# A change to a kernel

A Trainium2 kernel in Tile. Each change is traced through the code before it is run; then its result is given, and at the end why.

## The inputs

From the reference program:

~~~python
D_MODEL = 1024
BATCH = 1
SEQ = 512
DEPTH = 1
HEAD_DIM = 64
NA_HEADS = 8
NB_HEADS = 8
NB_KV_HEADS = 2
GRID_W = 64
NA_KH_MAX = 8
NA_KW = 16
WIN = 128
BLOCK = 128
ROPE_THETA = 10000.0
D_FF = 2816
EPS = 1e-6
WIDTH_A = NA_HEADS * HEAD_DIM
WIDTH_BQ = NB_HEADS * HEAD_DIM
WIDTH_BKV = NB_KV_HEADS * HEAD_DIM
D_IN = 3 * WIDTH_A + WIDTH_BQ + 2 * WIDTH_BKV + 2 * D_MODEL
SPLITS = (WIDTH_A, 2 * WIDTH_A, 3 * WIDTH_A,
          3 * WIDTH_A + WIDTH_BQ,
          3 * WIDTH_A + WIDTH_BQ + WIDTH_BKV,
          3 * WIDTH_A + WIDTH_BQ + 2 * WIDTH_BKV,
          3 * WIDTH_A + WIDTH_BQ + 2 * WIDTH_BKV + D_MODEL)
DEPTH_2 = 2
N_MIXERS = 2
CONV_K = 4
M_INNER = 2 * D_MODEL
M_HEADS = 4
M_DV = M_INNER // M_HEADS
M_DK = M_DV // 2
M_CHUNK = 64
R_WIDTH = 3 * D_MODEL // 2
R_BLOCKS = 8
R_BS = R_WIDTH // R_BLOCKS
LRU_C = 8.0
N_A = (DEPTH_2 + 1) // 2
N_B = DEPTH_2 // 2
_drawn_inputs = setup_inputs
def setup_inputs(seed=0):
    out = dict(first_inputs(seed))
    for name, value in second_inputs(seed + 1).items():
        if name != "x":
            out[name + "_2"] = value
    return out
def setup_inputs(seed=0):
    import zlib
    import numpy as np
    out = dict(_drawn_inputs(seed))
    spreads = {}
    factors = {'ffn1_norm': 3.975,
     'mix_norm': 8.0,
     'na_rpb': 5.038,
     'sink_logit': 8.0,
     'ffn2_norm': 4.755,
     'm_conv_b_2': 3.162,
     'm_b_i_2': 64.0,
     'm_skip_2': 3.59,
     'r_b_a_2': 55.734,
     'r_b_x_2': 29.102,
     'm_norm_w_2': 3.101}
    for name, (base, spread) in spreads.items():
        noise = np.random.default_rng([zlib.crc32(name.encode()), seed]).standard_normal(out[name].shape)
        drawn = base * np.exp(spread * noise) if base else spread * noise
        out[name] = __import__('jax').numpy.asarray(drawn.astype(out[name].dtype))
    for name, factor in factors.items():
        out[name] = (out[name] * factor).astype(out[name].dtype)
    return out
~~~

## The kernel

This version passes the check below. Parts that the changes do not touch are left out, as marked.

~~~python
from contextlib import ExitStack
import concourse.bass as bass
import concourse.tile as tile
from concourse import mybir
from concourse.masks import make_identity
from concourse._compat import with_exitstack
F32 = mybir.dt.float32
F32R = mybir.dt.float32r
AF = mybir.ActivationFunctionType
ALU = mybir.AluOpType
PSUM = bass.MemoryType.PSUM
P = 128
T = 512
D = 1024
KD = D // P
FF = 2816
KF = FF // P
EPS = 1e-6
NEG = -1e30
BIG = 3e38
WU = 1024
BOOST = 75
EVAC = 100
VEC = {}
_n = 0
for _name, _w in (
    ("g1", 8), ("gm", 8), ("g2", 8), ("gf", 8), ("l0", 8), ("l1", 8), ("fin", 8),
    ("mcw", 64), ("mcb", 16), ("mnw", 16), ("msk", 16),
    ("rcw", 48), ("rcb", 12), ("rba", 12), ("rbx", 12), ("lam", 12),
    ("sink", 8), ("bi", 1), ("bf", 1),
):
    VEC[_name] = (_n, _w)
    _n += _w
NVEC = _n
PAD = 414
@with_exitstack
def kernel_body(ctx: ExitStack, tc: tile.TileContext, a, out):
    nc = tc.nc
    V, S, G, PE = nc.vector, nc.scalar, nc.gpsimd, nc.tensor
    cp = ctx.enter_context(tc.tile_pool(name="cp", bufs=1))
    op = ctx.enter_context(tc.tile_pool(name="op", bufs=1))
    ap = ctx.enter_context(tc.tile_pool(name="ap", bufs=62))
    wp = ctx.enter_context(tc.tile_pool(name="wp", bufs=5))
    sp = ctx.enter_context(tc.tile_pool(name="sp", bufs=32))
    hp = ctx.enter_context(tc.tile_pool(name="hp", bufs=KD))
    rp = ctx.enter_context(tc.tile_pool(name="rp", bufs=2))
    vp = ctx.enter_context(tc.tile_pool(name="vp", bufs=5))
    dp = ctx.enter_context(tc.tile_pool(name="dp", bufs=12, space=bass.MemoryType.DRAM))
    pp = ctx.enter_context(tc.tile_pool(name="pp", bufs=4, space=PSUM))
    qp = ctx.enter_context(tc.tile_pool(name="qp", bufs=4, space=PSUM))
    def act_tile(dt=F32):
        return ap.tile([P, T], dt, tag="act", name="act")
    def bank():
        return pp.tile([P, T], F32, tag="bank", name="bank")
    def ctile(dt=F32):
        return ap.tile([P, T], dt, tag="act", name="chain")
    def cbank():
        return qp.tile([P, T], F32, tag="cbank", name="cbank")
    def small(n):
        return sp.tile([P, 16], F32, tag="small", name="small")[:, :n]
    def f(t):
        return t.bitcast(F32)
    vec = cp.tile([P, NVEC + PAD], F32, tag="vec", name="vec")
    S.dma_start(vec[:, :NVEC], a["vec"])
    def vc(name, i=0, n=None):
        o, w = VEC[name]
        return vec[:, o + i : o + i + (1 if n is None else n)]
    ident = cp.tile([P, P], F32, tag="ident", name="ident")
    make_identity(nc, ident)
    ones = op.tile([P, T], F32, tag="ones", name="ones")
    V.memset(ones, 1.0)
    warm = cp.tile([P, 1], F32, tag="warm", name="warm")
    S.activation(warm, ones[:, :1], AF.Silu)
    mhalf = cp.tile([P, 16], F32, tag="mhalf", name="mhalf")
    G.memset(mhalf, -0.5)
    def wload(src, cols=WU, adding=False):
        with tc.high_priority(offset=BOOST * (2 if adding else 1)):
            raw = wp.tile([P, WU], F32, tag="raw", name="raw", bufs=4)
            nc.sync.dma_start(raw[:, :cols], src)
            hi = wp.tile([P, WU], F32R, tag="hi", name="hi")
            S.copy(hi[:, :cols], raw[:, :cols])
            lo = wp.tile([P, WU], F32R, tag="lo", name="lo")
            if adding:
                S.activation(lo[:, :cols], f(hi[:, :cols]), AF.Copy, scale=-1.0)
                G.dma_start(lo[:, :cols], src, accum_op=ALU.add)
                return hi, lo
            V.tensor_tensor(lo[:, :cols], raw[:, :cols], f(hi[:, :cols]), op=ALU.subtract)
        return hi, lo
    with tc.high_priority(offset=1000):
        first = [wload(a["gu1"][0])]
    h = []
    for k in range(KD):
        t = hp.tile([P, T], F32, tag="h", name="h")
        with tc.high_priority(offset=1000):
            nc.sync.dma_start(t, a["xT"][k * P : (k + 1) * P, :])
        h.append(t)
    def mm3(ps, st, mv, start, stop):
        PE.matmul(ps, st[0], mv[0], start=start, stop=False)
        PE.matmul(ps, st[0], mv[1], start=False, stop=False)
        PE.matmul(ps, st[1], mv[0], start=False, stop=stop)
    def cut(pair, sl):
        return pair[0][:, sl], pair[1][:, sl]
    def split(x, mk=act_tile):
        hi = mk(F32R)
        S.copy(hi, x)
        lo = mk(F32R)
        V.tensor_tensor(lo, x, f(hi), op=ALU.subtract)
        return hi, lo
    def rowcol(t):
        return t.rearrange("p (r c) -> p r c", c=64)
    def colrow(t):
        return t.rearrange("p (c r) -> p r c", r=8)
    def operand(x, gain, perm=False):
        xs = []
        for k in range(KD):
            hi, lo = act_tile(F32R), act_tile(F32R)
            xi, hv, lv = (rowcol(x[k]), colrow(hi), colrow(lo)) if perm else (x[k], hi, lo)
            with tc.high_priority(offset=200):
                S.activation(hv, xi, AF.Copy, scale=gain[:, k : k + 1])
                V.scalar_tensor_tensor(lv, xi, gain[:, k : k + 1], f(hv), op0=ALU.mult, op1=ALU.subtract)
            xs.append((hi, lo))
        return xs
    def group(w, xs, ps=None, start=True, stop=True, base=0):
        if ps is None:
            ps = bank()
        n = len(xs)
        for k in range(n):
            c = (base + k) * P
            mm3(ps, cut(w, slice(c, c + P)), xs[k], start and k == 0, stop and k == n - 1)
        return ps
# ... lines 131 to 145 left out
        ps = cbank()
# ... lines 147 to 152 left out
    def rstd(ms):
        rs = small(4)
        V.tensor_scalar(rs, ms, 1.0 / D, EPS, op0=ALU.mult, op1=ALU.add)
        G.tensor_tensor(rs, rs, mhalf[:, :4], op=ALU.pow)
        return rs
    def rows(rs):
        ps = cbank()
        for b in range(4):
            PE.transpose(ps[:, b * P : (b + 1) * P], rs[:, b : b + 1].to_broadcast([P, P]), ident)
        rb = rp.tile([P, T], F32, tag="rb", name="rb")
        V.tensor_copy(rb, ps)
        return rb
    def opening(make, x, perm=False):
        gs = [make(0), make(1)]
        rs = rstd(sumsq(x, perm))
        gs.append(make(2))
        rb = rows(rs)
        gs.append(make(3))
        return gs, rs, rb
    def silu2(ps, rb):
        g = act_tile()
        with tc.high_priority(offset=EVAC):
            V.tensor_tensor(g, ps, rb, op=ALU.mult)
        S.activation(g, g, AF.Silu)
        return g
    def raw_load(parts, adds):
        raw = wp.tile([P, WU], F32, tag="raw", name="raw", bufs=4)
        c = 0
        for src in parts:
            n = src.shape[-1]
            nc.sync.dma_start(raw[:, c : c + n], src)
            c += n
        if adds is not None:
            G.dma_start(raw.rearrange("p (r c) -> p r c", r=2), adds.unsqueeze(1).to_broadcast([P, 2, T]),
                        accum_op=ALU.add)
        return raw
    def wsplit(raw):
        hi = wp.tile([P, WU], F32R, tag="hi", name="hi")
        S.copy(hi, raw)
        lo = wp.tile([P, WU], F32R, tag="lo", name="lo")
        V.tensor_tensor(lo, raw, f(hi), op=ALU.subtract)
        return hi, lo
    class Pair:
        def __init__(self, top, low, wide=False):
            self.top, self.low, self.w, self.wide = top, low, {}, wide
        def load(self):
            top, low = self.top, self.low
            with tc.high_priority(offset=BOOST):
                self.r2 = raw_load([low[:, T:], top[:, :T]], low[:, :T])
                self.r1 = raw_load([top], None)
        def halves(self, raw, one, two):
            hl = wsplit(raw)
            self.w[one], self.w[two] = cut(hl, slice(0, T)), cut(hl, slice(T, WU))
        def first(self):
            with tc.high_priority(offset=BOOST):
                self.halves(self.r1, "a11", "a12")
                self.halves(self.r2, "s1", "s3")
        def sums(self):
            r1, r2 = self.r1, self.r2
            with tc.high_priority(offset=BOOST):
                V.tensor_tensor(r2[:, :T], r2[:, :T], r1[:, :T], op=ALU.add)
                V.tensor_tensor(r2[:, T:], r2[:, :T], r1[:, T:], op=ALU.add)
                self.halves(r2, "s2", "s4")
        def last(self):
            with tc.high_priority(offset=BOOST):
                if self.wide:
                    t = wp.tile([P, WU], F32, tag="raw", name="raw", bufs=4)
                    hi, lo = (wp.tile([P, WU], F32R, tag=n, name=n) for n in ("hi", "lo"))
                else:
                    t, hi, lo = (vp.tile([P, T + 32], dt, tag="v", name="v") for dt in (F32, F32R, F32R))
                nc.sync.dma_start(t[:, :T], self.low[:, T:])
                S.copy(hi[:, :T], t[:, :T])
                V.tensor_tensor(lo[:, :T], t[:, :T], f(hi[:, :T]), op=ALU.subtract)
            self.w["a22"] = cut((hi, lo), slice(0, T))
    HT = T // 2
    L, R = slice(0, HT), slice(HT, T)
    def xhalves(x, gain, rb):
        b = {n: [] for n in ("b11", "b21", "b22", "t1", "t2", "t3", "t4")}
        def step(k):
            xn = []
            for i in (k, k + 4):
                t = act_tile()
                V.scalar_tensor_tensor(t, x[i], gain[:, i : i + 1], rb, op0=ALU.mult, op1=ALU.mult)
                xn.append(t)
            one, two = xn
            b1 = act_tile(F32R)
            S.copy(b1[:, L], one[:, L])
            V.tensor_tensor(b1[:, R], one[:, L], f(b1[:, L]), op=ALU.subtract)
            b["b11"].append((b1[:, L], b1[:, R]))
            b2 = split(two)
            b["b21"].append(cut(b2, L))
            b["b22"].append(cut(b2, R))
            t12, t34 = ctile(), ctile()
            V.tensor_tensor(t12[:, L], one[:, L], one[:, R], op=ALU.subtract)
            V.scalar_tensor_tensor(t12[:, R], t12[:, L], -1.0, two[:, R], op0=ALU.mult, op1=ALU.subtract)
            V.tensor_tensor(t34[:, L], two[:, R], one[:, R], op=ALU.subtract)
            V.scalar_tensor_tensor(t34[:, R], t12[:, R], -1.0, two[:, L], op0=ALU.mult, op1=ALU.subtract)
            for t, n in ((t12, ("t1", "t2")), (t34, ("t3", "t4"))):
                pr = split(t, ctile)
                b[n[0]].append(cut(pr, L))
                b[n[1]].append(cut(pr, R))
        return b, step
    def product(ps, w, xk):
        for k in range(4):
            mm3(ps, cut(w, slice(k * P, k * P + P)), xk[k], k == 0, k == 3)
    def quarters(t):
        return t.rearrange("p (r c) -> p r c", c=HT)
    def twice(t):
        return t.unsqueeze(1).to_broadcast([P, 2, HT])
    def pair_products(pair, b, nxt, between):
        w = pair.w
        if nxt:
            nxt.load()
        m = bank()
        product(m[:, L], w["a11"], b["b11"])
        p1 = ctile()
        with tc.high_priority(offset=EVAC):
            S.copy(p1[:, L], m[:, L])
        c1, c2 = cbank(), cbank()
        product(c1[:, L], w["a12"], b["b21"])
        if nxt:
            nxt.first()
        between(0)
        product(c2[:, L], w["s1"], b["t1"])
        product(c2[:, R], w["s3"], b["t3"])
        product(c1[:, R], w["s2"], b["t2"])
        one, two, v = act_tile(), act_tile(), act_tile()
        with tc.high_priority(offset=EVAC):
            V.tensor_tensor(quarters(one), quarters(c1), twice(p1[:, L]), op=ALU.add)
            V.tensor_tensor(quarters(v), quarters(c2), twice(one[:, R]), op=ALU.add)
            V.scalar_tensor_tensor(two[:, R], c2[:, R], 1.0, v[:, L], op0=ALU.mult, op1=ALU.add)
        between(1)
        c3 = bank()
        product(c3[:, L], w["s4"], b["b22"])
        if nxt:
            nxt.sums()
        product(c3[:, R], w["a22"], b["t4"])
        if nxt:
            nxt.last()
        with tc.high_priority(offset=EVAC):
            V.tensor_tensor(one[:, R], c3[:, L], v[:, L], op=ALU.add)
            V.tensor_tensor(two[:, L], c3[:, R], v[:, R], op=ALU.add)
        return one, two
    def hidden(pair, b, nxt, between):
        g, u = pair_products(pair, b, nxt, between)
        S.activation(g, g, AF.Silu)
        V.scalar_tensor_tensor(u, u, -1.0, g, op0=ALU.mult, op1=ALU.mult)
        return split(u)
    def ffn(x, gain, gu, dn, pre=None):
        xs = operand(x, gain)
        pre = pre or [wload(gu[0])]
        ws = pre
        pre, _, rb = opening(lambda n: group(ws[n] if n < len(ws) else wload(gu[n]), xs, (bank if n < 2 else cbank)()), x)
        def plain(j):
            pg, pu = pre[2 * j : 2 * j + 2] if j < 2 else [group(wload(gu[2 * j + i]), xs) for i in range(2)]
            s = silu2(pg, rb)
            u = act_tile()
            with tc.high_priority(offset=EVAC):
                V.tensor_tensor(u, pu, rb, op=ALU.mult)
            V.tensor_tensor(u, u, s, op=ALU.mult)
            return split(u)
        def down(o, w, base, us):
            ps = group(w, us, base=base)
            with tc.high_priority(offset=EVAC):
                V.scalar_tensor_tensor(x[o], ps, 0.5, x[o], op0=ALU.mult, op1=ALU.add)
        def down_two(o, k0):
            c = slice(k0 * P, k0 * P + T)
            with tc.high_priority(offset=BOOST):
                raw = raw_load([dn[o][:, c], dn[o + 1][:, c]], None)
                return wsplit(raw)
        b, step = xhalves(x, gain, rb)
        pr = [plain(0), plain(1)]
        for k in range(4):
            step(k)
        pr += [plain(2), plain(3)]
        def down_job(j):
            if j >= 20:
                return lambda i: None
            o, got, us = 2 * (j % 4), [], old
            def step(i):
                if i < 0:
                    got.append(down_two(o, 4 * (j // 4 - 1)))
                else:
                    down(o + i, got[0], 4 * i, us)
            return step
        cur = Pair(gu[8], gu[9])
# ... lines 339 to 355 left out
    def mixer(x):
        xs = operand(x, vc("gm", 0, 8), perm=True)
        win = a["win"]
        pre, rs, rb = opening(lambda n: group(wload(win[4 * (n % 2) + n // 2]), xs, (bank if n < 2 else cbank)()), x, True)
        def q_group(i):
            ps = pre[2 * i] if i < 2 else group(wload(win[i]), xs)
            t = act_tile()
            with tc.high_priority(offset=EVAC):
                V.scalar_tensor_tensor(t, ps, 0.125, rb, op0=ALU.mult, op1=ALU.mult)
            return t
        def k_group(i):
            ps = pre[2 * i + 1] if i < 2 else group(wload(win[4 + i]), xs)
            t = act_tile()
            with tc.high_priority(offset=EVAC):
                V.tensor_tensor(t, ps, rb, op=ALU.mult)
            return t
        def v_groups():
            vps = [bank() for _ in range(4)]
            for kk in range(4):
                w = wload(win[8 + kk])
                for b in range(4):
                    for j in range(2):
                        k = 2 * kk + j
                        mm3(vps[b], cut(xs[k], slice(b * P, b * P + P)), cut(w, slice(j * T, (j + 1) * T)),
                            k == 0, k == KD - 1)
            for b in range(4):
                t = vp.tile([P, T + 32], F32, tag="v", name="v")
                with tc.high_priority(offset=EVAC):
                    S.activation(t[:, :T], vps[b], AF.Copy, scale=rs[:, b : b + 1])
                va.append(t)
        rope_t = {}
        def rope_tables():
            for i in range(2):
                t = act_tile()
                S.dma_start(t, a["rope"][i])
                rope_t[i] = t
        def rope(ps, scale):
            t = act_tile()
            with tc.high_priority(offset=EVAC):
                V.scalar_tensor_tensor(rowcol(t), colrow(ps), scale, colrow(rb), op0=ALU.mult, op1=ALU.mult)
            r = act_tile()
            for q in range(4):
                s = q ^ 1
                nc.sync.dma_start(r[32 * q : 32 * q + 32, :], t[32 * s : 32 * s + 32, :])
            V.tensor_tensor(t, t, rope_t[0], op=ALU.mult)
            V.tensor_tensor(r, r, rope_t[1], op=ALU.mult)
            V.tensor_tensor(t, t, r, op=ALU.add)
            return t
        def kb_group():
            rope_tables()
            bk.append(rope(group(wload(win[16]), xs), 1.0))
        def qb_group(i):
            bq.append(rope(group(wload(win[12 + i]), xs), 0.125))
        def vb_group():
            ps = group(wload(win[17]), xs)
            t = act_tile()
            with tc.high_priority(offset=EVAC):
                V.tensor_tensor(rowcol(t), colrow(ps), colrow(rb), op=ALU.mult)
            pv = bank()
            for b in range(4):
                PE.transpose(pv[:, b * P : (b + 1) * P], t[:, b * P : (b + 1) * P], ident)
            vb = act_tile()
            S.copy(vb, pv)
            bv.append(vb)
        def gate(i):
            ps = group(wload(win[i]), xs)
            g = act_tile()
            with tc.high_priority(offset=EVAC):
                V.tensor_tensor(g, ps, rb, op=ALU.mult)
            S.activation(g, g, AF.Tanh, scale=0.5)
            return g
        def branch(br, o2, gts, y):
            w = wload(br[o2])
            for j in range(2):
                ps = group(w, y, base=4 * j)
                g = gts[2 * o2 + j]
                with tc.high_priority(offset=EVAC):
                    V.scalar_tensor_tensor(g, g, 1.0, ps, op0=ALU.add, op1=ALU.mult)
        def softmax(ps, n, e, bt, nm, sm, i, init):
            sx = ctile()
            V.tensor_tensor_reduce(sx[:, :n], ps, bt, scale=-1.0, scalar=init, op0=ALU.add, op1=ALU.min,
                                   accum_out=nm[:, i : i + 1])
            S.activation(e, sx[:, :n], AF.Exp, bias=nm[:, i : i + 1], scale=-1.0, accum_out=sm[:, i : i + 1])
        qc, kc, va, bk, bq, bv, ga, gb, ya, yb = ([] for _ in range(10))
        bias = {}
        def bias_tile(i):
            if i not in bias:
                bias[i] = ctile()
                S.dma_start(bias[i], a["bias"][i])
        def na_scores(i, hf):
# ... lines 446 to 502 left out
        def gqa_consts():
            m = ctile()
            G.memset(m[:, :384], 0.0)
            G.affine_select(m[:, 0:128], m[:, 0:128], pattern=[[1, 128]], compare_op=ALU.is_ge, fill=NEG,
                            base=0, channel_multiplier=-1)
            G.affine_select(m[:, 256:384], m[:, 256:384], pattern=[[-1, 128]], compare_op=ALU.is_ge, fill=NEG,
                            base=0, channel_multiplier=1)
            mask.append(m)
            t = cp.tile([P, 8], F32, tag="nsink", name="nsink")
            V.tensor_scalar(t, vc("sink", 0, 8), -1.0, None, op0=ALU.mult)
            nsink.append(t)
# ... lines 514 to 556 left out
        def gqa_out(nb, po):
            if not yb:
                yb.extend((act_tile(F32R), act_tile(F32R)) for _ in range(4))
            for i in range(4):
                hv, lv = (colrow(z)[:, 2 * nb : 2 * nb + 2, :] for z in yb[i])
                pi = rowcol(po)[:, 2 * i : 2 * i + 2, :]
                S.copy(hv, pi)
                V.tensor_tensor(lv, pi, f(hv), op=ALU.subtract)
        def add_gate(lst, i):
            lst.append(gate(i))
# ... lines 567 to 578 left out
        def fills(n=1):
            for _ in range(n):
                if fill:
                    fill.pop()()
        its = [(i, hf) for i in range(4) for hf in range(2)]
# ... lines 584 to 617 left out
    mixer(h)
    ffn(h, vc("g2", 0, 8), a["gu2"], a["dn2"])
    def mlstm(x):
        g0 = small(8)
        V.tensor_tensor(g0, vc("gf", 0, 8), vc("l0", 0, 8), op=ALU.mult)
        xs = operand(x, g0)
        with tc.high_priority(offset=BOOST):
            raw = wp.tile([P, WU], F32, tag="raw", name="raw", bufs=4)
            nc.sync.dma_start(raw, a["mif"])
            wf = wp.tile([P, WU], F32R, tag="hi", name="hi")
            S.copy(wf, raw)
            w2, r2 = (z.rearrange("p (k m) -> p k m", m=P)[:, :, 64:] for z in (wf, raw))
            V.tensor_tensor(w2, r2, f(w2), op=ALU.subtract)
        psf = cbank()
        for k in range(KD):
            for i in range(2):
                PE.matmul(psf, wf[:, k * P : (k + 1) * P], xs[k][i], start=k + i == 0, stop=k + i == KD)
        pre = [group(wload(a["mh"][0][0]), xs)]
        s1 = sumsq(x)
        s2 = sumsq(x, gain=vc("gf", 0, 8))
        pre += [group(wload(a["mh"][0][j]), xs) for j in (1, 2)]
        rs1 = rstd(s1)
        ms = small(4)
        V.tensor_tensor(ms, rs1, rs1, op=ALU.mult)
        V.tensor_tensor(ms, ms, s2, op=ALU.mult)
        rs = rstd(ms)
        V.tensor_tensor(rs, rs, rs1, op=ALU.mult)
        rsh = small(4)
        V.tensor_scalar(rsh, rs, 0.5, None, op0=ALU.mult)
        rb = rows(rs)
        neg = cp.tile([P, 64], F32, tag="neg", name="neg")
        V.tensor_scalar(neg, vc("mcw", 0, 64), -1.0, None, op0=ALU.mult)
        nwh = cp.tile([P, 16], F32, tag="nwh", name="nwh")
        V.tensor_copy(nwh, vc("mnw", 0, 16))
        skq = cp.tile([P, 16], F32, tag="skq", name="skq")
        V.tensor_copy(skq, vc("msk", 0, 16))
        R = slice(0, 4)
        gT, em, cT = (cp.tile([P, 16], F32, tag=n, name=n) for n in ("gT", "em", "cT"))
        def row():
            return ctile()[R, :]
        def row_sum(ps):
            t = ctile()
            S.copy(t[0:64, :], ps[64:128, :])
            V.tensor_tensor(t[0:64, :], ps[0:64, :], t[0:64, :], op=ALU.add)
            return t
        def gate_rows():
            it, ft = row(), row()
            pf = row_sum(psf)
            V.tensor_tensor(it, pf[0:4, :], rb[0:4, :], op=ALU.mult)
            V.tensor_scalar(it, it, vc("bi")[R], None, op0=ALU.add)
            V.tensor_tensor(ft, pf[32:36, :], rb[32:36, :], op=ALU.mult)
            V.tensor_scalar(ft, ft, vc("bf")[R], None, op0=ALU.add)
            ps = cbank()
            for b in range(4):
                PE.transpose(ps[:, 4 * b : 4 * b + 4], ft[:, b * P : (b + 1) * P], ident[R, R])
            fT, t = small(16), small(16)
            V.tensor_copy(fT, ps[:, :16])
            V.scalar_tensor_tensor(t, fT, -1.0, fT, op0=ALU.mult, op1=ALU.max)
            S.activation(t, t, AF.Exp, scale=-1.0)
            l = log1p(t, lambda: small(16))
            V.scalar_tensor_tensor(fT, fT, 0.0, l, op0=ALU.min, op1=ALU.subtract)
            ps = cbank()
            for b in range(4):
                PE.transpose(ps[R, b * P : (b + 1) * P], fT[:, 4 * b : 4 * b + 4], ident)
            ct, gt, cm = row(), row(), row()
            V.tensor_tensor_scan(ct, ones[R, :], ps[R, :], 0.0, op0=ALU.mult, op1=ALU.add)
            V.tensor_tensor(gt, it, ct, op=ALU.subtract)
            V.tensor_tensor_scan(cm, ones[R, :], gt, 0.0, op0=ALU.mult, op1=ALU.max)
            V.tensor_tensor(ct, ct, cm, op=ALU.add)
            ps = cbank()
            for i, t in enumerate((gt, ct, cm)):
                for b in range(4):
                    c = 16 * i + 4 * b
                    PE.transpose(ps[:, c : c + 4], t[:, b * P : (b + 1) * P], ident[R, R])
            V.tensor_copy(gT, ps[:, 0:16])
            S.activation(em, ps[:, 16:32], AF.Exp, scale=-1.0)
            V.tensor_copy(cT, ps[:, 32:48])
        def residual():
            rb1 = rows(rs1)
            for k in range(KD):
                V.scalar_tensor_tensor(x[k], x[k], vc("gf", k), rb1, op0=ALU.mult, op1=ALU.mult)
        st = [dict() for _ in range(4)]
        b, step = xhalves(x, g0, rb)
        def pair_of(n, hd, j):
            m = hd + 1 if n == "x" else hd
            c = j + (4 if n == "z" else 0)
            return Pair(a["mh"][m][c], a["mh"][m][c + 1], True)
        def pair_run(jobs):
            cur = pair_of(*jobs[0])
            cur.load()
            cur.first()
            cur.sums()
            cur.last()
            for i, (n, hd, j) in enumerate(jobs):
                if n is None:
                    hd()
                    continue
                more = [q for q in jobs[i + 1 :] if q[0]]
                nxt = pair_of(*more[0]) if more else None
                one, two = pair_products(cur, b, nxt, lambda i: None)
                cur = nxt
                if n == "z":
                    S.activation(one, one, AF.Silu)
                    S.activation(two, two, AF.Silu, scale=-1.0)
                    st[hd].setdefault("z2", []).extend((one, two))
                else:
                    s_ = st[hd + 1]
                    for t, sign in ((one, 1), (two, -1)):
                        hi, lo = act_tile(F32R), act_tile(F32R)
                        S.activation(hi, t, AF.Copy, scale=float(sign))
                        if sign > 0:
                            V.tensor_tensor(lo, t, f(hi), op=ALU.subtract)
                        else:
                            V.scalar_tensor_tensor(lo, t, -1.0, f(hi), op0=ALU.mult, op1=ALU.subtract)
                        s_.setdefault("xm", []).append((hi, lo))
                        s_.setdefault("xr", []).append((t, sign))
        def x_proj(hd):
            xm, xr = [], []
            for j in range(4):
                ps = pre.pop(0) if pre else group(wload(a["mh"][hd][j]), xs)
                t = act_tile()
                with tc.high_priority(offset=EVAC):
                    V.tensor_tensor(t, ps, rb, op=ALU.mult)
                xm.append(split(t))
                xr.append((t, 1))
            st[hd].update(xm=xm, xr=xr)
        def x_conv(hd):
            xc2, xcs = [], []
            for j, (t, sign) in enumerate(st[hd].pop("xr")):
                c = conv(t, "mcw", 16, "mcb", 4 * hd + j, neg if sign < 0 else None)
                S.activation(c, c, AF.Silu)
                xc2.append(c)
                xcs.append(split(c))
            st[hd].update(xc2=xc2, xcs=xcs)
        def v_proj(hd):
            xm = st[hd].pop("xm")
            vps = [bank() for _ in range(4)]
            for kk in range(2):
                w = wload(a["mh"][hd][14 + kk], adding=True)
                for b in range(4):
                    for j in range(2):
                        k = 2 * kk + j
                        mm3(vps[b], cut(xm[k], slice(b * P, b * P + P)), cut(w, slice(j * T, (j + 1) * T)),
                            k == 0, k == 3)
            vt = []
            for b in range(4):
                hi = vp.tile([P, T + 32], F32R, tag="v", name="v")
                lo = act_tile(F32R)
                with tc.high_priority(offset=EVAC):
                    S.copy(hi[:, :T], vps[b])
                    V.tensor_tensor(lo, vps[b], f(hi[:, :T]), op=ALU.subtract)
                G.memset(hi[:, T : T + 2].bitcast(F32), 1.0)
                vt.append((hi, lo))
            st[hd]["v"] = vt
        def qk_proj(hd):
            xcs = st[hd].pop("xcs")
            qk = []
            for i in range(2):
                w = wload(a["mh"][hd][12 + i], adding=True)
                w3 = tuple(z.rearrange("p (k m) -> p k m", k=4) for z in w)
                for m in range(2):
                    ps = bank()
                    for k in range(4):
                        mm3(ps, tuple(z[:, k, m * P : (m + 1) * P] for z in w3), xcs[k], k == 0, k == 3)
                    hi, lo = act_tile(F32R), act_tile(F32R)
                    scale = (1.0 / 16, 1.0)[i]
                    with tc.high_priority(offset=EVAC):
                        S.activation(hi, ps, AF.Copy, scale=scale)
                        V.scalar_tensor_tensor(lo, ps, scale, f(hi), op0=ALU.mult, op1=ALU.subtract)
                    qk.append((hi, lo))
            st[hd]["qk"] = qk
        def o_proj(hd):
            ops = [bank() for _ in range(4)]
            for kk in range(4):
                w = wload(a["mh"][hd][8 + kk])
                for b in range(4):
                    for j in range(2):
                        k = 2 * kk + j
                        mm3(ops[b], cut(xs[k], slice(b * P, b * P + P)), cut(w, slice(j * T, (j + 1) * T)),
                            k == 0, k == KD - 1)
            ot = []
            for b in range(4):
                t = ctile()
                with tc.high_priority(offset=EVAC):
                    S.activation(t, ops[b], AF.Tanh, scale=rsh[:, b : b + 1])
                if hd:
                    d = dp.tile([P, T], F32, tag="og", name="og")
                    nc.sync.dma_start(d, t)
                    t = d
                ot.append(t)
            st[hd]["o"] = ot
        def o_load(hd):
            for b_ in range(4):
                t = act_tile()
                nc.sync.dma_start(t, st[hd]["o"][b_])
                st[hd]["o"][b_] = t
        def scores(hd):
            qk = st[hd].pop("qk")
            ps = cbank()
            for b in range(4):
                c = 4 * b + hd
                PE.transpose(ps[:, b * P : (b + 1) * P], cT[:, c : c + 1].to_broadcast([P, P]), ident)
            cb = ctile()
            V.tensor_copy(cb, ps)
            sm = []
            for s in range(4):
                n = T - s * P
                ps = cbank()
                for k in range(2):
                    mm3(ps[:, :n], cut(qk[2 + k], slice(s * P, s * P + P)), cut(qk[k], slice(s * P, T)), k == 0, k == 1)
                e = ctile()
                V.tensor_scalar(e[:, :n], cb[:, s * P :], gT[:, 4 * s + hd : 4 * s + hd + 1], 0.0,
                                op0=ALU.subtract, op1=ALU.max)
                S.activation(e[:, :n], e[:, :n], AF.Exp, scale=-1.0)
                G.affine_select(e[:, :P], e[:, :P], pattern=[[1, P]], compare_op=ALU.is_ge, fill=0.0,
                                base=0, channel_multiplier=-1)
                V.tensor_tensor(e[:, :n], ps[:, :n], e[:, :n], op=ALU.mult)
                hi, lo = act_tile(F32R), act_tile(F32R)
                S.copy(hi[:, :n], e[:, :n])
                V.tensor_tensor(lo[:, :n], e[:, :n], f(hi[:, :n]), op=ALU.subtract)
                sm.append((hi, lo))
            st[hd]["sm"] = sm
        def numer(hd):
            sm, vt, qp = st[hd].pop("sm"), st[hd].pop("v"), st[hd]["o"]
            s1, s2, dn, ss = small(4), small(4), small(4), small(4)
            for b in range(4):
                pa, pb = cbank(), cbank()
                for s in range(b + 1):
                    wh, wl = cut(sm[s], slice((b - s) * P, (b - s) * P + P))
                    vh, vl = vt[s]
                    for ps, c0, c1, n in ((pa, 0, 256, 256), (pb, 256, 514, 258)):
                        PE.matmul(ps[:, :n], wh, vh[:, c0:c1], start=s == 0, stop=False)
                        PE.matmul(ps[:, :256], wh, vl[:, c0 : c0 + 256], start=False, stop=False)
                        PE.matmul(ps[:, :n], wl, vh[:, c0:c1], start=False, stop=s == b)
                V.tensor_copy(dn[:, b : b + 1], pb[:, 256:257])
                t = qp[b]
                V.scalar_tensor_tensor(t[:, :256], t[:, :256], 1.0, pa[:, :256], op0=ALU.add, op1=ALU.mult,
                                       accum_out=s1[:, b : b + 1])
                V.scalar_tensor_tensor(t[:, 256:], t[:, 256:], 1.0, pb[:, :256], op0=ALU.add, op1=ALU.mult,
                                       accum_out=s2[:, b : b + 1])
            V.tensor_tensor(s1, s1, s2, op=ALU.add)
            V.tensor_scalar(s1, s1, -1.0 / T, None, op0=ALU.mult)
            for b in range(4):
                t = ctile()
                S.activation(t, qp[b], AF.Square, bias=s1[:, b : b + 1], accum_out=ss[:, b : b + 1])
            w_ = small(4)
            V.scalar_tensor_tensor(dn, dn, -1.0, dn, op0=ALU.mult, op1=ALU.max)
            V.tensor_tensor(dn, dn, em.rearrange("p (b h) -> p h b", h=4)[:, hd, :], op=ALU.max)
            V.reciprocal(w_, dn)
            V.tensor_scalar(w_, w_, 0.5, None, op0=ALU.mult)
            V.tensor_tensor(ss, ss, w_, op=ALU.mult)
            V.tensor_tensor(ss, ss, w_, op=ALU.mult)
            V.tensor_scalar(ss, ss, 1.0 / T, EPS, op0=ALU.mult, op1=ALU.add)
            G.tensor_tensor(ss, ss, mhalf[:, :4], op=ALU.pow)
            V.tensor_tensor(w_, w_, ss, op=ALU.mult)
            for b in range(4):
                V.tensor_scalar(qp[b], qp[b], s1[:, b : b + 1], w_[:, b : b + 1], op0=ALU.add, op1=ALU.mult)
        def y_out(hd):
            qp, xc2, z2 = st[hd].pop("o"), st[hd].pop("xc2"), st[hd].pop("z2")
            ys = []
            for j in range(4):
                ps = cbank()
                for b in range(4):
                    PE.transpose(ps[:, b * P : (b + 1) * P], qp[b][:, j * P : (j + 1) * P], ident)
                i = 4 * hd + j
                S.activation(xc2[j], xc2[j], AF.Copy, scale=skq[:, i : i + 1])
                V.scalar_tensor_tensor(xc2[j], ps, nwh[:, i : i + 1], xc2[j], op0=ALU.mult, op1=ALU.add)
                V.tensor_tensor(xc2[j], xc2[j], z2[j], op=ALU.mult)
                ys.append(split(xc2[j], ctile))
            st[hd]["y"] = ys
        def out_proj(hd, o0=0, o1=4):
            ys = st[hd]["y"]
            for o2 in range(o0, o1):
                w = wload(a["mo"][hd][o2], adding=True)
                for j in range(2):
                    ps = group(w, ys, base=4 * j)
                    o = 2 * o2 + j
                    with tc.high_priority(offset=EVAC):
                        V.tensor_tensor(x[o], ps, x[o], op=ALU.add)
        x_proj(0)
        gate_rows()
        x_conv(0)
        for hd in range(4):
            o_proj(hd)
        for k in range(4):
            step(k)
        residual()
        v_proj(0)
        qk_proj(0)
        for hd in range(3):
            z = [("z", hd, 0), ("z", hd, 2)]
            xj = [("x", hd, 0), ("x", hd, 2)]
            scores(hd)
            if hd:
                o_load(hd)
            pair_run(z + [(None, lambda: numer(hd), 0)] + xj)
            y_out(hd)
            v_proj(hd + 1)
            x_conv(hd + 1)
            if hd < 2:
                out_proj(hd)
            else:
                pair_run([("z", 3, 0), ("z", 3, 2)])
            qk_proj(hd + 1)
        scores(3)
        o_load(3)
        out_proj(2, 0, 1)
        numer(3)
        out_proj(2, 1, 3)
        y_out(3)
        out_proj(2, 3, 4)
        out_proj(3)
    def log1p(y, mk):
        z = mk()
        V.tensor_scalar(z, y, 2.0, None, op0=ALU.add)
        V.reciprocal(z, z)
        V.tensor_tensor(z, z, y, op=ALU.mult)
        z2 = mk()
        V.tensor_tensor(z2, z, z, op=ALU.mult)
        p = mk()
        V.tensor_scalar(p, z2, 1.0 / 19, None, op0=ALU.mult)
        for d in range(17, 1, -2):
            V.scalar_tensor_tensor(p, p, 1.0 / d, z2, op0=ALU.add, op1=ALU.mult)
        V.scalar_tensor_tensor(p, p, 1.0, z, op0=ALU.add, op1=ALU.mult)
        V.tensor_scalar(p, p, 2.0, None, op0=ALU.mult)
        return p
    def conv(t, w, nt, b, i, taps=None):
        c = act_tile()
        taps = vc(w, 0, 4 * nt) if taps is None else taps
        def tap(j):
            return taps[:, j * nt + i : j * nt + i + 1]
        V.tensor_scalar(c, t, tap(3), vc(b, i), op0=ALU.mult, op1=ALU.add)
        for j in range(2, -1, -1):
            s = 3 - j
            V.scalar_tensor_tensor(c[:, s:], t[:, : T - s], tap(j), c[:, s:], op0=ALU.mult, op1=ALU.add)
        return c
    mlstm(h)
    def rglru(x):
        xs = operand(x, vc("l1", 0, 8))
        pre, _, rb = opening(lambda j: group(wload(a["rxr"][j]), xs, (bank if j < 2 else cbank)()), x)
# ... lines 958 to 963 left out
        S.activation(t, t, AF.Exp, scale=-1.0)
# ... lines 965 to 967 left out
        V.tensor_tensor(spl, spl, l, op=ALU.add)
        sp4, sp2 = small(12), small(12)
        V.tensor_scalar(sp4, spl, -4.0, None, op0=ALU.mult)
        V.tensor_scalar(sp2, spl, 2.0, None, op0=ALU.mult)
        blocks = ((0, 0), (1, 0), (0, 1), (1, 1), (2, 1), (1, 2), (2, 2))
        st = [dict() for _ in range(4)]
        def x_proj(p):
            xc, xcs = [], []
            for j in range(3):
                i = 3 * p + j
                ps = pre.pop(0) if pre else group(wload(a["rxr"][i]), xs)
                t = act_tile()
                with tc.high_priority(offset=EVAC):
                    V.tensor_tensor(t, ps, rb, op=ALU.mult)
                c = conv(t, "rcw", 12, "rcb", i)
                xc.append(c)
                xcs.append(split(c))
            st[p].update(xc=xc, xcs=xcs)
        def g_proj(p):
            st[p]["z2"] = [silu2(group(wload(a["rg"][3 * p + j]), xs), rb) for j in range(3)]
# ... lines 988 to 1004 left out
        def recur(p):
# ... lines 1006 to 1024 left out
            return ys
        def out_proj(hf, ys, o0=0, o1=KD):
            for o in range(o0, o1):
                ps = group(wload(a["ro"][hf][o], 6 * P), ys)
                with tc.high_priority(offset=EVAC):
                    V.scalar_tensor_tensor(x[o], ps, 0.5, x[o], op0=ALU.mult, op1=ALU.add)
# ... lines 1031 to 1072 left out
def layouts(inputs):
    import numpy as np
    i = {k: np.asarray(v) for k, v in inputs.items()}
    def kt(w):
        k, m = w.shape
        return np.ascontiguousarray(w.reshape(k // P, P, m).transpose(1, 0, 2)).reshape(P, -1)
    def cols(w):
        return [kt(w[:, c : c + P]) for c in range(0, w.shape[1], P)]
    def kpairs(w):
        return [kt(w[k : k + 2 * P]) for k in range(0, w.shape[0], 2 * P)]
# ... lines 1083 to 1089 left out
    a["win"] = np.stack(
        cols(w[:, 0:512]) + cols(w[:, 512:1024]) + kpairs(w[:, 1024:1536])
        + cols(w[:, 1536:2048][:, perm]) + cols(w[:, 2048:2304]) + cols(w[:, 2304:]))
    def two(w):
        c = cols(w)
        return np.stack([np.concatenate(c[j : j + 2], axis=1) for j in range(0, 8, 2)])
# ... lines 1096 to 1145 left out
    def pv(v):
        return v.reshape(-1, P).T
    def head4(v):
        o = np.zeros((P, 1), np.float32)
        o[:4, 0] = v
        return o
    parts = {
# ... lines 1153 to 1158 left out
        "lam": pv(i["r_lam_2"][0]), "sink": np.tile(i["sink_logit"][0][None, :], (P, 1)),
# ... lines 1160 to 1163 left out
def kernel(**inputs):
# ... lines 1165 to 1170 left out
    args = {
        k: nc.dram_tensor(f"in_{k}_dram", v.shape, mybir.dt.from_np(v.dtype), kind="ExternalInput").ap()
        for k, v in lay.items()
    }
    out = nc.dram_tensor("out_0_dram", (T, D), F32, kind="ExternalOutput").ap()
# ... lines 1176 to 1181 left out
~~~

## The check

Each version is built for the chip and then run in the instruction-level simulator with its race detector on. The run must end, and the outputs must be finite and agree with the reference within bounds. A version can fail by a data race, a semaphore race, a deadlock, NaN or inf, wrong values, a read of memory that it has not written, or a refusal by the build. The simulator fills memory that was never written with NaN and refuses most reads of bytes that still belong to an earlier tile. Tile gives a tile its slot at its first write; tiles of one tag take their slots in the order in which the code first writes them, while other ready work may be reordered; a deadlock over slots is found when the kernel is built. The race detector takes semaphore waits and drains, with what follows from them, as order. Queue order serves between TensorE's matmuls and transposes, except in the row-tile case below; on another engine it does not order a compute instruction's write after an earlier compute instruction's read, whatever the distance. It also counts as data races, when nothing orders them, two engines on one PSUM bank and 32-partition quadrant, reads included; two matmuls from different row tiles of one tiling mode into one bank and quadrant; and two Pool instructions in which different Q7 cores both read or both write the same 16 partitions, the cores being counted from each operand's start partition. A wait on an engine's compute instruction covers its earlier compute instructions. Most reads of SBUF or PSUM bytes last written under another tensor's name are refused, padding included.

## Change 1, to the kernel above

~~~diff
--- before.py
+++ after.py
@@ -39,13 +39,15 @@
     V, S, G, PE = nc.vector, nc.scalar, nc.gpsimd, nc.tensor
     cp = ctx.enter_context(tc.tile_pool(name="cp", bufs=1))
     op = ctx.enter_context(tc.tile_pool(name="op", bufs=1))
-    ap = ctx.enter_context(tc.tile_pool(name="ap", bufs=62))
+    ap = ctx.enter_context(tc.tile_pool(name="ap", bufs=40))
     wp = ctx.enter_context(tc.tile_pool(name="wp", bufs=5))
     sp = ctx.enter_context(tc.tile_pool(name="sp", bufs=32))
+    gp = ctx.enter_context(tc.tile_pool(name="gp", bufs=2))
     hp = ctx.enter_context(tc.tile_pool(name="hp", bufs=KD))
     rp = ctx.enter_context(tc.tile_pool(name="rp", bufs=2))
+    xp = ctx.enter_context(tc.tile_pool(name="xp", bufs=18))
     vp = ctx.enter_context(tc.tile_pool(name="vp", bufs=5))
-    dp = ctx.enter_context(tc.tile_pool(name="dp", bufs=12, space=bass.MemoryType.DRAM))
+    dp = ctx.enter_context(tc.tile_pool(name="dp", bufs=16, space=bass.MemoryType.DRAM))
     pp = ctx.enter_context(tc.tile_pool(name="pp", bufs=4, space=PSUM))
     qp = ctx.enter_context(tc.tile_pool(name="qp", bufs=4, space=PSUM))
     def act_tile(dt=F32):
@@ -53,7 +55,7 @@
     def bank():
         return pp.tile([P, T], F32, tag="bank", name="bank")
     def ctile(dt=F32):
-        return ap.tile([P, T], dt, tag="act", name="chain")
+        return xp.tile([P, T], dt, tag="chain", name="chain")
     def cbank():
         return qp.tile([P, T], F32, tag="cbank", name="cbank")
     def small(n):
@@ -276,11 +278,12 @@
         product(c2[:, L], w["s1"], b["t1"])
         product(c2[:, R], w["s3"], b["t3"])
         product(c1[:, R], w["s2"], b["t2"])
-        one, two, v = act_tile(), act_tile(), act_tile()
+        t = gp.tile([P, 2 * T], F32, tag="four", name="four")
+        v = act_tile()
         with tc.high_priority(offset=EVAC):
-            V.tensor_tensor(quarters(one), quarters(c1), twice(p1[:, L]), op=ALU.add)
-            V.tensor_tensor(quarters(v), quarters(c2), twice(one[:, R]), op=ALU.add)
-            V.scalar_tensor_tensor(two[:, R], c2[:, R], 1.0, v[:, L], op0=ALU.mult, op1=ALU.add)
+            V.tensor_tensor(quarters(t)[:, 0:4:3], quarters(c1), twice(p1[:, L]), op=ALU.add)
+            V.tensor_tensor(quarters(v), quarters(c2), twice(t[:, 3 * HT :]), op=ALU.add)
+            V.scalar_tensor_tensor(t[:, 3 * HT :], c2[:, R], 1.0, v[:, L], op0=ALU.mult, op1=ALU.add)
         between(1)
         c3 = bank()
         product(c3[:, L], w["s4"], b["b22"])
@@ -290,9 +293,8 @@
         if nxt:
             nxt.last()
         with tc.high_priority(offset=EVAC):
-            V.tensor_tensor(one[:, R], c3[:, L], v[:, L], op=ALU.add)
-            V.tensor_tensor(two[:, L], c3[:, R], v[:, R], op=ALU.add)
-        return one, two
+            V.tensor_tensor(t[:, HT : 3 * HT], c3, v, op=ALU.add)
+        return t[:, :T], t[:, T:]
     def hidden(pair, b, nxt, between):
         g, u = pair_products(pair, b, nxt, between)
         S.activation(g, g, AF.Silu)
@@ -385,8 +387,9 @@
                 va.append(t)
         rope_t = {}
         def rope_tables():
+            both = gp.tile([P, 2 * T], F32, tag="four", name="four")
             for i in range(2):
-                t = act_tile()
+                t = both[:, i * T : (i + 1) * T]
                 S.dma_start(t, a["rope"][i])
                 rope_t[i] = t
         def rope(ps, scale):
@@ -417,9 +420,15 @@
             vb = act_tile()
             S.copy(vb, pv)
             bv.append(vb)
+        room = []
         def gate(i):
             ps = group(wload(win[i]), xs)
-            g = act_tile()
+            if i < 20:
+                if not room:
+                    room.append(gp.tile([P, 2 * T], F32, tag="four", name="four"))
+                g = room[0][:, (i - 18) * T : (i - 17) * T]
+            else:
+                g = act_tile()
             with tc.high_priority(offset=EVAC):
                 V.tensor_tensor(g, ps, rb, op=ALU.mult)
             S.activation(g, g, AF.Tanh, scale=0.5)
@@ -645,12 +654,12 @@
         rsh = small(4)
         V.tensor_scalar(rsh, rs, 0.5, None, op0=ALU.mult)
         rb = rows(rs)
-        neg = cp.tile([P, 64], F32, tag="neg", name="neg")
-        V.tensor_scalar(neg, vc("mcw", 0, 64), -1.0, None, op0=ALU.mult)
         nwh = cp.tile([P, 16], F32, tag="nwh", name="nwh")
         V.tensor_copy(nwh, vc("mnw", 0, 16))
         skq = cp.tile([P, 16], F32, tag="skq", name="skq")
         V.tensor_copy(skq, vc("msk", 0, 16))
+        neg = cp.tile([P, 64], F32, tag="neg", name="neg")
+        V.tensor_scalar(neg, vc("mcw", 0, 64), -1.0, None, op0=ALU.mult)
         R = slice(0, 4)
         gT, em, cT = (cp.tile([P, 16], F32, tag=n, name=n) for n in ("gT", "em", "cT"))
         def row():
@@ -699,48 +708,49 @@
         st = [dict() for _ in range(4)]
         b, step = xhalves(x, g0, rb)
         def pair_of(n, hd, j):
-            m = hd + 1 if n == "x" else hd
             c = j + (4 if n == "z" else 0)
-            return Pair(a["mh"][m][c], a["mh"][m][c + 1], True)
+            return Pair(a["mh"][hd][c], a["mh"][hd][c + 1], True)
         def pair_run(jobs):
-            cur = pair_of(*jobs[0])
+            todo = [q for q in jobs if isinstance(q, tuple)]
+            cur = pair_of(*todo.pop(0))
             cur.load()
             cur.first()
             cur.sums()
             cur.last()
-            for i, (n, hd, j) in enumerate(jobs):
-                if n is None:
-                    hd()
+            for q in jobs:
+                if not isinstance(q, tuple):
+                    q()
                     continue
-                more = [q for q in jobs[i + 1 :] if q[0]]
-                nxt = pair_of(*more[0]) if more else None
+                n, hd, _ = q
+                nxt = pair_of(*todo.pop(0)) if todo else None
                 one, two = pair_products(cur, b, nxt, lambda i: None)
                 cur = nxt
-                if n == "z":
-                    S.activation(one, one, AF.Silu)
-                    S.activation(two, two, AF.Silu, scale=-1.0)
-                    st[hd].setdefault("z2", []).extend((one, two))
-                else:
-                    s_ = st[hd + 1]
-                    for t, sign in ((one, 1), (two, -1)):
-                        hi, lo = act_tile(F32R), act_tile(F32R)
-                        S.activation(hi, t, AF.Copy, scale=float(sign))
-                        if sign > 0:
-                            V.tensor_tensor(lo, t, f(hi), op=ALU.subtract)
-                        else:
-                            V.scalar_tensor_tensor(lo, t, -1.0, f(hi), op0=ALU.mult, op1=ALU.subtract)
-                        s_.setdefault("xm", []).append((hi, lo))
-                        s_.setdefault("xr", []).append((t, sign))
-        def x_proj(hd):
+                for t, sign in ((one, 1), (two, -1)):
+                    if n == "z":
+                        z = act_tile()
+                        S.activation(z, t, AF.Silu, scale=float(sign))
+                        st[hd].setdefault("z2", []).append(z)
+                        continue
+                    hi, lo = act_tile(F32R), act_tile(F32R)
+                    S.activation(hi, t, AF.Copy, scale=float(sign))
+                    if sign > 0:
+                        V.tensor_tensor(lo, t, f(hi), op=ALU.subtract)
+                    else:
+                        V.scalar_tensor_tensor(lo, t, -1.0, f(hi), op0=ALU.mult, op1=ALU.subtract)
+                    st[hd].setdefault("xm", []).append((hi, lo))
+                    st[hd].setdefault("xr", []).append((t, sign))
+        def x_first():
             xm, xr = [], []
             for j in range(4):
-                ps = pre.pop(0) if pre else group(wload(a["mh"][hd][j]), xs)
-                t = act_tile()
+                ps = pre.pop(0) if pre else group(wload(a["mh"][0][j]), xs)
+                if j % 2 == 0:
+                    four = gp.tile([P, 2 * T], F32, tag="four", name="four")
+                t = four[:, j % 2 * T : j % 2 * T + T]
                 with tc.high_priority(offset=EVAC):
                     V.tensor_tensor(t, ps, rb, op=ALU.mult)
                 xm.append(split(t))
                 xr.append((t, 1))
-            st[hd].update(xm=xm, xr=xr)
+            st[0].update(xm=xm, xr=xr)
         def x_conv(hd):
             xc2, xcs = [], []
             for j, (t, sign) in enumerate(st[hd].pop("xr")):
@@ -797,27 +807,25 @@
                             k == 0, k == KD - 1)
             ot = []
             for b in range(4):
-                t = ctile()
+                t = act_tile()
                 with tc.high_priority(offset=EVAC):
                     S.activation(t, ops[b], AF.Tanh, scale=rsh[:, b : b + 1])
-                if hd:
-                    d = dp.tile([P, T], F32, tag="og", name="og")
-                    nc.sync.dma_start(d, t)
-                    t = d
-                ot.append(t)
+                d = dp.tile([P, T], F32, tag="og", name="og")
+                nc.sync.dma_start(d, t)
+                ot.append(d)
             st[hd]["o"] = ot
         def o_load(hd):
-            for b_ in range(4):
+            for i in range(4):
                 t = act_tile()
-                nc.sync.dma_start(t, st[hd]["o"][b_])
-                st[hd]["o"][b_] = t
+                nc.sync.dma_start(t, st[hd]["o"][i])
+                st[hd]["o"][i] = t
         def scores(hd):
             qk = st[hd].pop("qk")
             ps = cbank()
             for b in range(4):
                 c = 4 * b + hd
                 PE.transpose(ps[:, b * P : (b + 1) * P], cT[:, c : c + 1].to_broadcast([P, P]), ident)
-            cb = ctile()
+            cb = vp.tile([P, T + 32], F32, tag="v", name="v")[:, :T]
             V.tensor_copy(cb, ps)
             sm = []
             for s in range(4):
@@ -825,7 +833,7 @@
                 ps = cbank()
                 for k in range(2):
                     mm3(ps[:, :n], cut(qk[2 + k], slice(s * P, s * P + P)), cut(qk[k], slice(s * P, T)), k == 0, k == 1)
-                e = ctile()
+                e = rp.tile([P, T], F32, tag="rb", name="rb")
                 V.tensor_scalar(e[:, :n], cb[:, s * P :], gT[:, 4 * s + hd : 4 * s + hd + 1], 0.0,
                                 op0=ALU.subtract, op1=ALU.max)
                 S.activation(e[:, :n], e[:, :n], AF.Exp, scale=-1.0)
@@ -883,7 +891,7 @@
                 S.activation(xc2[j], xc2[j], AF.Copy, scale=skq[:, i : i + 1])
                 V.scalar_tensor_tensor(xc2[j], ps, nwh[:, i : i + 1], xc2[j], op0=ALU.mult, op1=ALU.add)
                 V.tensor_tensor(xc2[j], xc2[j], z2[j], op=ALU.mult)
-                ys.append(split(xc2[j], ctile))
+                ys.append(split(xc2[j]))
             st[hd]["y"] = ys
         def out_proj(hd, o0=0, o1=4):
             ys = st[hd]["y"]
@@ -894,31 +902,29 @@
                     o = 2 * o2 + j
                     with tc.high_priority(offset=EVAC):
                         V.tensor_tensor(x[o], ps, x[o], op=ALU.add)
-        x_proj(0)
+        x_first()
         gate_rows()
-        x_conv(0)
         for hd in range(4):
             o_proj(hd)
-        for k in range(4):
-            step(k)
+            step(hd)
         residual()
         v_proj(0)
+        x_conv(0)
+        pair_run([("z", 0, 0)])
         qk_proj(0)
         for hd in range(3):
-            z = [("z", hd, 0), ("z", hd, 2)]
-            xj = [("x", hd, 0), ("x", hd, 2)]
+            nx = hd + 1
             scores(hd)
-            if hd:
-                o_load(hd)
-            pair_run(z + [(None, lambda: numer(hd), 0)] + xj)
+            o_load(hd)
+            xj = [("x", nx, 0), ("x", nx, 2)]
+            pair_run(([("z", hd, 0)] if hd else []) + [("z", hd, 2), lambda: numer(hd)] + xj
+                     + ([("z", 3, 0), ("z", 3, 2)] if hd == 2 else []))
             y_out(hd)
-            v_proj(hd + 1)
-            x_conv(hd + 1)
+            v_proj(nx)
+            x_conv(nx)
             if hd < 2:
                 out_proj(hd)
-            else:
-                pair_run([("z", 3, 0), ("z", 3, 2)])
-            qk_proj(hd + 1)
+            qk_proj(nx)
         scores(3)
         o_load(3)
         out_proj(2, 0, 1)
~~~

### Trace

Step 1. Hunks in order.
- Pools: `ap` goes from 62 to 40 slots, `dp` from bufs=12 to bufs=16; new `gp` has 2 slots and `xp` has 18.
- `ctile` takes tag `chain` from `xp` instead of `act`.
- `pair_products`: `one` and `two` become halves of one `[P, 2*T]` tile, tag `four`; `v` stays `act`.
- `rope_tables`: both tables in one `four` tile.
- `gate`: gates 18 and 19 in one `four` tile.
- `neg` moves below `nwh` and `skq`.
- `pair_of` and `pair_run`: index `hd` directly, a `todo` list, fresh `z` act tiles, `xr` keeps slices of the `four` tile.
- `x_first` replaces `x_proj`, with results in `four` tiles.
- `o_proj`, `o_load`: every head goes through DRAM.
- `scores`: `cb` moves to tag `v`, `e` to tag `rb`.
- `y_out`: splits go to `act`.
- Driver: steps interleaved with `o_proj`; z(0,0) runs early; z(3,0) and z(3,2) join the `hd == 2` run, ahead of `x_conv(3)`.

Step 2. Space. Before, `act` took 62*2048 = 126976 bytes per partition. After: 40*2048 + 2*4096 + 18*2048 = 81920 + 8192 + 36864 = 126976. The growth is zero, and the other SBUF pools are unchanged, so the total is that of the earlier version.

Step 3. Arithmetic of `pair_products`. Does the four-quarter tile give the old values? Call its quarters q0 to q3. `quarters(t)[:, 0:4:3]` names q0 and q3. So q0 = c1L + p1 (old `one` L) and q3 = c1R + p1 (old temporary `one` R). `v` = c2 + q3 in both halves, then q3 = c2R + vL, which is old `two` R. The last line, `t[:, HT : 3 * HT]` = c3 + v, gives q1 = c3L + vL and q2 = c3R + vR, the old `one` R and `two` L. Each instruction has one PSUM input and one SBUF input on VectorE, and the Trainium skill's PSUM page allows one tensor input from PSUM. q3 is read into `v` before it is overwritten, and that pair is a tracked dependency. Values agree.

Step 4. Tag `chain`, 18 slots. Each `step(k)` leaves four tiles (two splits of two). At k=3, 12 are held, then `t12`, `t34`, and four split tiles: 18. It fits exactly. Afterwards 16 remain, and `p1` plus one `numer` temporary reach 18. `gate_rows` takes at most seven or so, all dead before the steps need their room. In `ffn` the same 16 + `p1` fit.

Step 5. Tags `rb` and `v`. Does `e` collide with a live `rb`? `rb` is last read by `step(3)` and `rb1` by `residual()`, both ahead of `scores(0)` in the code and needing nothing from it. Four `e` tiles then rotate over two slots, each freed by its `lo` subtract. For `v`: four `hi` tiles of `v_proj` plus `cb` make five of five, and `numer` frees the four before the next `v_proj`. Both close.

Step 6. Output gates through DRAM. `o_proj` writes `d` 16 times, each time a new DRAM tile; `o_load(hd)` runs before `numer(hd)` for 0, 1, 2, and `o_load(3)` stays before `numer(3)`. Every output-gate byte `numer` reads is written first by a load, whose source is a tracked DRAM tile.

Step 7. Tag `act` in `mlstm`, 40 slots. At `step(3)`: xs 16, xm 8, b 12, two `xn`: 38. At `scores(0)`: b 12, v `lo` 4, xc2 4, z2 2, qk 8, sm 8: 38; qk is freed before `o_load` needs four. At `y_out(0)`: b 12, xc2 4, z2 4, o 4, xm 8, ys 8 at most: 40. Count alone does not exhaust it. Mixer attention code is partly left out, so its counts are not formed here.

Step 8. Tag `four` before the last heads. In the mixer, the rope pair and `room` are two tiles for two slots. Gate 18 takes columns 0:T and 19 takes T:2T. In `x_first`, j=0 and j=2 each open one tile: two held as `xr` of head 0. `x_conv(0)` now stands before `pair_run([("z", 0, 0)])`, so both are freed for it.
 - hd=0: z(0,2) takes a tile, and the two `S.activation(z, t, ...)` free it. x(1,0) and x(1,2) take A and B, held by `setdefault("xr", []).append((t, sign))`. The run ends, and `x_conv(1)` frees both.
 - hd=1: z(1,0) and z(1,2) pass through, x(2,0) and x(2,2) are held, then `x_conv(2)` frees them.

Step 9. hd=2. The job list is z(2,0), z(2,2), numer, x(3,0), x(3,2), z(3,0), z(3,2). x(3,0) fills A and x(3,2) fills B; both slices sit in `st[3]["xr"]`. Next, z(3,0) writes a third tile C through `V.tensor_tensor(quarters(t)[:, 0:4:3], ...)`. Both slots of `gp` are taken. Who releases A or B? Their last readers are the taps in `conv(t, ...)`, called by `x_conv(nx)` with nx=3, which stands after the whole `pair_run`, `y_out(2)` and `v_proj(3)`.

Step 10. Could the scheduler hoist `x_conv(3)` ahead of C? Its first instruction writes `c = act_tile()`. Tiles of tag `act` are first written in code order. Between x(3,2) and that `c` stands z(3,0)'s `v = act_tile()`, first written by `V.tensor_tensor(quarters(v), quarters(c2), twice(t[:, 3 * HT :]))`, which reads C. So `c` waits for `v`, `v` waits for C, C waits for A or B to be released, and that release waits for `c` and its taps. The cycle is closed. Free `act` slots (about 32 of 40 held at that point) do not help, since order rather than count blocks `c`.

Step 11. Did removed code avoid this? The deleted `else: pair_run([("z", 3, 0), ("z", 3, 2)])` stood after `x_conv(hd + 1)`. In addition, `one` and `two` were ordinary `act` tiles of a 62-slot tag. Both of those are gone.

Step 12. Remaining places. `neg` is written before its first use in a conv with negative sign. The `todo` list pairs each job with the next correctly: the first pop is `cur`, each later pop is `nxt`, and the last gets None. Head 0's indices stay `a["mh"][0]`. No other fault appears in the printed lines.

Step 13. Weighing. Values, space and the other tags hold up; the `four` tag needs three live tiles with two slots in the hd=2 run. The cycle follows from the fixed first-write order, so it exists on every schedule and should be found when the kernel is built, before any simulated access. The forecast is a deadlock over slots.

Verdict before the run: it deadlocks (chance of passing: 4 in 100).

### Result

The version deadlocked.

~~~text
DeadlockException: Deadlock detected!
Tile four_14195 (needed by I-14197, InstTensorTensor from kernel.py::284) is waiting for a slot of tag 'four' (without tag= or offset=, a tile's tag is its name) of pool 'gp' (bufs=2); all of that tag's slots are held by four_13935, four_14065.
Tile cbank_14342 (needed by I-14343, InstMatmult from kernel.py::889) is waiting for a slot of tag 'cbank' (without tag= or offset=, a tile's tag is its name) of pool 'qp' (bufs=4); all of that tag's slots are held by cbank_14137, cbank_14138, cbank_14257, cbank_14258.
Tile hi_14822 (needed by I-14823, InstTensorCopy from kernel.py::83) is waiting for a slot of tag 'hi' (without tag= or offset=, a tile's tag is its name) of pool 'wp' (bufs=5); all of that tag's slots are held by hi_14396, hi_14427, hi_14518, hi_14559, hi_14679.
Tile bank_14392 (needed by I-14413, InstMatmult from kernel.py::100) is waiting for a slot of tag 'bank' (without tag= or offset=, a tile's tag is its name) of pool 'pp' (bufs=4); all of that tag's slots are held by bank_14200, bank_14312, bank_14390, bank_14391.
Tile raw_15008 (needed by I-15009, InstDMACopy from kernel.py::81) is waiting for a slot of tag 'raw' (without tag= or offset=, a tile's tag is its name) of pool 'wp' (bufs=4); all of that tag's slots are held by raw_14820, raw_14855, raw_14938, raw_14973.
If the tiles on a line above must be live at the same time, raise bufs= for their tag or give some of them another tag.
  line 1182, in kernel: with tile.TileContext(nc) as tc:
~~~

## Trying a fix

Steps 9 and 10 found this: four_14195, needed by I-14197 at line 284, is z(3,0)'s tile C; four_13935 and four_14065 fill `gp` (bufs=2) as A and B. The two z(3) jobs must follow `x_conv(3)`, as the deleted `else` had them.

~~~diff
--- before.py
+++ after.py
@@ -918,6 +918,5 @@
             o_load(hd)
             xj = [("x", nx, 0), ("x", nx, 2)]
-            pair_run(([("z", hd, 0)] if hd else []) + [("z", hd, 2), lambda: numer(hd)] + xj
-                     + ([("z", 3, 0), ("z", 3, 2)] if hd == 2 else []))
+            pair_run(([("z", hd, 0)] if hd else []) + [("z", hd, 2), lambda: numer(hd)] + xj)
             y_out(hd)
             v_proj(nx)
@@ -925,4 +924,6 @@
             if hd < 2:
                 out_proj(hd)
+            else:
+                pair_run([("z", 3, 0), ("z", 3, 2)])
             qk_proj(nx)
         scores(3)
~~~

After `x_conv(3)` both `four` tiles are free, and each z job releases its own. Tag `act` is tightest in the moved run: b 12, v `lo` 4, xc2 4, xcs 8, ys 8 and z2 4 make 40 of 40; b is released before `qk_proj(3)` adds 8. Space is unchanged. The remaining risk is `rglru` with 40 `act` slots, partly in left-out lines, whose own shortage this deadlock could have hidden. A pass is likely. Chance of passing: 85 in 100.

The patched version passed the check.

The pass confirms that the moved run cures the fault, with `gp` at two slots; the patched version was not run on a chip. It also clears `rglru`, a risk the forecast drew partly from left-out lines. The forecast's 40 `act` tiles are an upper count: the products that last read b come before z(3,2)'s `z` writes. Given up: loading z(3,0)'s weights during x(3,2)'s products. No other printed place needs mending.

## Why change 1 failed

The deciding rule is the check's stated one: tiles of one tag are first written in code order. It keeps `c = act_tile()` in `x_conv(3)` behind z(3,0)'s `v`, whose first write reads the missing tile. Before the change the z(3) run stood after `x_conv(3)`, and `one` and `two` were `act` tiles. The waits on other tags are likely consequences.

On a chip. The build stops while the instructions are being ordered, so no program exists and nothing reaches a chip.

The trace in hindsight. The trace's forecast was right, and by the real cause. Steps 9 and 10 decided it and hold: two slots kept by head 3's x tiles, and the `act` order that keeps `x_conv(3)` behind z(3,0).

Recounted: 81920 + 8192 + 36864 = 126976 bytes; 12 + 6 = 18 `chain` tiles at `step(3)`; 16 + 8 + 12 + 2 = 38 `act` tiles there; 12 + 4 + 4 + 4 + 8 = 32 at z(3,0).

Step 4's `ffn` count rests partly on left-out lines, and step 7 left the mixer's `act` count open. The patched version passes with the same pools, so neither tag deadlocks there, and the values stay within bounds.

To carry over. When results move into a small tag of their own and jobs are also reordered, count the live tiles of that tag at each job up to the call that holds their last reader. Then check whether a tag's first-write order or a dependency on data pins that reader behind the waiting job.
